# Hybrid layer step: convolution, pooling, memory attention and gated feed-forward

A Trainium2 kernel in Tile, and a series of changes to it. Each change is traced through the code, then its result is given.

All on-chip data lives in one SBUF tile `M` and one PSUM tile `P`; the code hands out fixed offsets and 2048-word slots, so a write and any other access to the same words are kept in program order. Weights and cached keys arrive as units: `emit_dma` loads raw halves, `convert_next` splits most of those not of kind "R" into an fp16 high and low part, and `pump` or `get` places most units in a slot. The convolution stage runs eight channel pairs through the Tensor engine, then 31 taps on the Vector engine (`conv_dve`) or on the Scalar and Pool engines (`conv_pool`), with a separate path for the samples. Layer norm (begun before it), output projection and residual norms follow in `natural_stage`, whose last steps overlap the start of the next stage. Attention over memory, pooling and the feed-forward part reuse the same `G0` area once earlier buffers there are dead.

## The inputs

The reference program's inputs, by name, type and shape:

~~~text
x_prompt: float32 [1, 512, 1024]
x_sample: float32 [8, 8, 1024]
mem_prompt: float32 [1, 256, 1024]
state_conv: float32 [1, 8, 30, 1024]
state_pool: float32 [1, 8, 15, 1024]
state_ffn: float32 [2, 8, 2, 5632]
cache_mem_k: float32 [2, 8, 256, 4, 256]
cache_mem_v: float32 [2, 8, 256, 4, 256]
norm_gains: float32 [2, 7, 1024]
a_w_in: float32 [1, 1024, 2048]
a_b_in: float32 [1, 2048]
a_w_dw: float32 [1, 31, 1024]
a_b_dw: float32 [1, 1024]
a_ln_g: float32 [1, 1024]
a_ln_b: float32 [1, 1024]
a_w_out: float32 [1, 1024, 1024]
a_b_out: float32 [1, 1024]
p_w_group: float32 [1, 4, 256, 256]
p_scale: float32 [1, 1024]
c_w_q: float32 [2, 1024, 1024]
c_w_kv: float32 [2, 1024, 2048]
c_w_o: float32 [2, 1024, 1024]
f_w_up: float32 [2, 1024, 5632]
f_w_dw: float32 [2, 3, 5632]
f_b_dw: float32 [2, 5632]
f_w_down: float32 [2, 2816, 1024]
~~~

## The kernel

This version passes the check below. Parts that the changes do not touch are left out, as marked.

~~~python
from collections import deque
from contextlib import ExitStack
import concourse.bass as bass
import concourse.tile as tile
from concourse import mybir
from concourse.masks import make_identity
F32 = mybir.dt.float32
F16 = mybir.dt.float16
AF = mybir.ActivationFunctionType
ALU = mybir.AluOpType
AX = mybir.AxisListType
D = 1024
SEQ = 512
NB = 8
NS = 8
TS = NB * NS
CW = 31
NMEM = 256
NH = 4
DFF = 2816
NFF = DFF // 128
POOLW = (2, 4, 8, 16)
PP = 15
RMS_EPS = 1e-6
LN_EPS = 1e-5
WS = 64.0
IWS = 1.0 / WS
GS = 8.0
PSC = 4096.0
EXT = 594
TAPN = 592
class Rot:
    def __init__(self, items):
        self.items, self.i = items, -1
    def __call__(self):
        self.i = (self.i + 1) % len(self.items)
        return self.items[self.i]
class Step:
    def __init__(self, tc, ctx, ins, outs):
        self.tc, self.nc, self.A, self.O = tc, tc.nc, ins, outs
        nw = 53200
        sb = ctx.enter_context(tc.tile_pool(name="sb", bufs=1))
        ps = ctx.enter_context(tc.tile_pool(name="ps", bufs=1, space=bass.MemoryType.PSUM))
        dr = ctx.enter_context(tc.tile_pool(name="dr", bufs=1, space=bass.MemoryType.DRAM))
        self.M = sb.tile([128, nw], F32, name="mem")
        self.P = ps.tile([128, 4096], F32, name="psum")
        self.KVD = dr.tile([2, 2, 2, 128, D], F32, name="kvd")
        off = 0
        def take(n):
            nonlocal off
            o, off = off, off + n
            return o
# ... lines 53 to 79 left out
    def f(self, off, n, P=128):
        return self.M[:P, off:off + n]
    def h(self, off, n16, P=128):
        return self.M[:P, off:off + n16 // 2].bitcast(F16)
    def bank(self, b, n=512, P=128):
        return self.P[:P, b * 512:b * 512 + n]
    def sc(self, n=1):
        i = self.small()
        if i + n > 88:
            self.small.i = n - 1
            i = 0
        else:
            self.small.i = i + n - 1
        return self.f(self.SM0 + i, n)
    def slot(self, key=None):
        if key and self.lent and key[0] in ("K", "V") and key[2] in self.lent_to:
            return self.lent.pop(0)
        if key and key[0] == "kv" and self.spare:
            return self.spare.popleft()
        assert self.free, "no slot"
        return self.free.popleft()
    def slot_off(self, s):
        if s >= 100:
            return s
        return self.R0 + 2048 * s
    def release(self, s):
        if s < 100:
            self.free.append(s)
        elif s in self.spares:
            self.spare.append(s)
    def mm(self, out, a, b, start, stop):
        self.nc.tensor.matmul(out, a, b, start=start, stop=stop)
    def tr(self, out, in_):
        P = in_.shape[0]
        self.nc.tensor.matmul(out, in_, self.ident[:P, :P], is_transpose=True, start=True, stop=True)
    def cp(self, out, in_, scale=1.0):
        self.nc.scalar.activation(out, in_, AF.Copy, scale=scale)
    def lo(self, out, src, hi, scale=1.0):
        self.nc.vector.scalar_tensor_tensor(out, src, scale, hi, op0=ALU.mult, op1=ALU.subtract)
    def build_units(self):
        A = self.A
        units = []
        def ws(name, w):
            v = w.rearrange("(k p) n -> p k n", p=128)
            def add(tag, c0):
                units.append(((name, tag), [v[:, 0:4, c0:c0 + 256], v[:, 4:8, c0:c0 + 256]], WS, None))
            return add
        def nat(name, w, nk):
            v = w.rearrange("(k p) n -> p k n", p=128)
            for j in range(nk // 2):
                units.append(((name, j), [v[:, 2 * j, :], v[:, 2 * j + 1, :]], WS, None))
        add = ws("in", A["a_w_in"][0])
        def kv(l, n):
            v = A["c_w_kv"][l].rearrange("(k p) n -> p k n", p=128)
            for g in range(2):
                units.append((("kv", l, n, g),
                              [v[:, 4 * g:4 * g + 2, n * 512:n * 512 + 512],
                               v[:, 4 * g + 2:4 * g + 4, n * 512:n * 512 + 512]], *((1.0, "R") if l == 0 else (WS, None))))
# ... lines 138 to 153 left out
            def smp(nm, src, b):
                v = src[l, b].rearrange("(t p) h d -> t p (h d)", p=128)
                units.append(((nm, l, b), [v[0], v[1]], 1.0, "T" if nm == "K" else None))
# ... lines 157 to 174 left out
    def emit_dma(self, upto):
        while self.n_dma < min(upto, 2 * len(self.units)):
            u, half = divmod(self.n_dma, 2)
            src = self.units[u][1][half]
            if self.units[u][3] == "R":
                if u not in self.direct:
                    return
                dst = self.f(self.direct[u] + half * 1024, 1024)
            else:
                self.rawat[self.n_dma] = self.rawq()
                dst = self.f(self.RAW0 + self.rawat[self.n_dma] * 1024, 1024)
            if len(src.shape) == 3:
                dst = dst.rearrange("p (a b) -> p a b", a=src.shape[1])
            elif len(src.shape) == 4:
                dst = dst.rearrange("p (a b c) -> p a b c", a=src.shape[1], b=src.shape[2])
            self.nc.sync.dma_start(dst, src)
            self.n_dma += 1
    def convert_next(self, off):
        key, _, scale, kind = self.units[self.n_cv]
        if key in self.after:
            self.nc.gpsimd.tensor_copy(self.h(off, 2)[:, 0:1], self.after[key])
        if key[0] in ("K", "V") and key[2] == "P":
            assert self.kv_done[key[1]]
        if kind == "R":
            n = 2 * self.n_cv + 1
# ... lines 200 to 202 left out
            self.n_cv += 1
            return key
        for half in range(2):
            n = 2 * self.n_cv + half
            self.emit_dma(n + 1)
            raw = self.f(self.RAW0 + self.rawat[n] * 1024, 1024)
            if kind is None:
                hi = self.h(off + half * 512, 1024)
                lo = self.h(off + 1024 + half * 512, 1024)
                self.cp(hi, raw, scale)
                if key[0] == "V" and (key[2], half) in self.VPOOL:
                    self.nc.gpsimd.tensor_tensor(lo, raw, hi, op=ALU.subtract)
                else:
                    self.lo(lo, raw, hi, scale)
            else:
                v = self.h(off, 4096).rearrange("p (s c m) -> p s c m", s=2, c=8)
                dst = [v[:, i, :, half * 128:half * 128 + 128] for i in range(2)]
                if key[2] in self.KPE:
                    self.split_T(raw, 128, *dst)
                else:
                    self.split_D(raw, self.turn_buf(), dst)
            self.emit_dma(n + 1 + self.ahead(n))
        self.n_cv += 1
        return key
    def ahead(self, n):
        m = n + 1 + self.NRAW
        for u in range((n + 1) // 2, min(m // 2 + 1, len(self.units))):
            key = self.units[u][0]
            if key[0] in ("K", "V") and key[2] == "P" and not self.kv_done[key[1]]:
                return max(0, 2 * u - (n + 1))
        return self.NRAW
    def pump(self, n=1):
        while n > 0 and self.n_cv < len(self.units):
            key = self.units[self.n_cv][0]
            if not self.free and not (key[0] == "kv" and self.spare) and not (self.lent and key[0] in ("K", "V") and key[2] in self.lent_to):
                return
            s = self.slot(key)
            self.have[self.convert_next(self.slot_off(s))] = s
            n -= 1
    def get(self, key):
        while key not in self.have:
            s = self.slot(self.units[self.n_cv][0])
            self.have[self.convert_next(self.slot_off(s))] = s
        return self.slot_off(self.have[key])
    def drop(self, key):
        self.release(self.have.pop(key))
    def gain(self, ap, o=None):
        if o is None:
            o = self.GAIN0 + self.gq() * D
        g = self.f(o, D)
        self.nc.sync.dma_start(g, ap.partition_broadcast(128))
        return g
    def rstd(self, ms, P, eps):
        a, r = self.sc(), self.sc()
        self.nc.gpsimd.tensor_scalar(a[:P], ms, 1.0, eps, op0=ALU.mult, op1=ALU.add)
        self.nc.gpsimd.tensor_tensor(r[:P], a[:P], self.mhalf[:P], op=ALU.pow)
        return r[:P]
    def post_norm(self, src, t, P, scale, g, tmp, add=None):
        x = self.f(self.X0 + t * D, D, P)
        tmp = tmp[:P]
        ms = self.sc()[:P]
        self.nc.scalar.activation(tmp, src, AF.Square, scale=1.0 / 32, accum_out=ms)
        r = self.rstd(ms, P, RMS_EPS * scale * scale)
        self.nc.vector.scalar_tensor_tensor(tmp, src, r, g[:P], op0=ALU.mult, op1=ALU.mult)
        (add or self.nc.vector).tensor_tensor(x, x, tmp, op=ALU.add)
    def pre_norm(self, x, P, g, h0):
        h0 = h0[:P]
        ms = self.sc()[:P]
        self.nc.scalar.activation(h0, x, AF.Square, scale=1.0 / 32, accum_out=ms)
        r = self.rstd(ms, P, RMS_EPS)
        self.nc.vector.scalar_tensor_tensor(h0, x, r, g[:P], op0=ALU.mult, op1=ALU.mult)
    def split_T(self, h0, P, hi, lo):
        for q in range(2):
            t = self.bank(self.trb()).rearrange("p (c m) -> p c m", c=4)
            for j in range(4):
                c = q * 4 + j
                self.tr(t[:, j, :P], h0[:P, c * 128:(c + 1) * 128])
            hh = hi[:, q * 4:q * 4 + 4]
            self.cp(hh, t[:, :, :P])
            self.nc.vector.tensor_tensor(lo[:, q * 4:q * 4 + 4], t[:, :, :P], hh, op=ALU.subtract)
    def split_D(self, src, o, dst):
        hi, lo = self.h(o, 1024), self.h(o + 512, 1024)
        self.cp(hi, src)
        self.nc.vector.tensor_tensor(lo, src, hi, op=ALU.subtract)
        self.nc.sync.dma_start_transpose(out=dst[0], in_=hi)
        self.nc.sync.dma_start_transpose(out=dst[1], in_=lo)
    def HT(self):
        return self.h(self.HT0, 8192).rearrange("p (c s m) -> p c s m", c=8, s=2)
    def HTs(self):
        return self.h(self.HT0 + 4096, 1024).rearrange("p (c s m) -> p c s m", c=8, s=2)
    def ht_views(self, t):
        if t < 4:
            v = self.HT()[:, :, :, t * 128:(t + 1) * 128]
        else:
            v = self.HTs()
        return v[:, :, 0, :], v[:, :, 1, :]
    def ws_prompt(self, out, off, c0, m0=0, m1=512):
        hi = self.h(off, 2048).rearrange("p (k n) -> p k n", k=8)
        lo = self.h(off + 1024, 2048).rearrange("p (k n) -> p k n", k=8)
        H = self.HT()
        o = out[:, m0:m1]
        for k in range(8):
            self.mm(o, hi[:, k, c0:c0 + 128], H[:, k, 0, m0:m1], k == 0, False)
            self.mm(o, hi[:, k, c0:c0 + 128], H[:, k, 1, m0:m1], False, False)
            self.mm(o, lo[:, k, c0:c0 + 128], H[:, k, 0, m0:m1], False, k == 7)
    def ws_sample(self, out, off, c0):
        hi = self.h(off, 2048).rearrange("p (k n) -> p k n", k=8)
        lo = self.h(off + 1024, 2048).rearrange("p (k n) -> p k n", k=8)
        H = self.HTs()
        for k in range(8):
            self.mm(out, hi[:, k, c0:c0 + 128], H[:, k, 0], k == 0, False)
            self.mm(out, hi[:, k, c0:c0 + 128], H[:, k, 1], False, False)
            self.mm(out, lo[:, k, c0:c0 + 128], H[:, k, 0], False, k == 7)
    def ws_both(self, outp, outs, off, c0):
        hi = self.h(off, 2048).rearrange("p (k n) -> p k n", k=8)
        lo = self.h(off + 1024, 2048).rearrange("p (k n) -> p k n", k=8)
        H, S = self.HT(), self.HTs()
# ... lines 320 to 328 left out
    def nat_w(self, off, kk):
        return (self.h(off + kk * 512, 1024), self.h(off + 1024 + kk * 512, 1024))
    def nat_prompt(self, acc, act, woff, nk, hook=None):
        for k in range(nk):
            if k == nk - 1 and hook:
# ... lines 334 to 342 left out
            for n in range(2):
                self.mm(acc[:, n * 512:n * 512 + 512], a, wh[:, n * 512:n * 512 + 512], False, en)
    def nat_last(self, acc, act, woff, nk, half):
        for n in range(2):
            c = slice(n * 512, n * 512 + 512)
# ... lines 348 to 353 left out
            half(n)
    def nat_sample(self, acc, act, woff, nk, order=None, hooks=None):
        order = order or list(range(nk))
        for i, k in enumerate(order):
# ... lines 358 to 366 left out
    def fold(self, acc, tmp, out):
        self.cp(tmp[:64], acc[64:128])
        self.nc.vector.tensor_tensor(out[:64], acc[:64], tmp[:64], op=ALU.add)
    def natural_stage(self, act_p, act_s, woff, nk, chain, fin, tmps, pre=None, post=None,
                      order=None, hooks=None):
        hook = None
        for t in range(4):
            if pre:
                pre(t)
            acc = self.bank(self.acc(), 1024)
            self.nat_prompt(acc, lambda k, s: act_p(t, k, s), woff, nk, hook)
            chain(t, 128, acc)
            hook = (lambda t=t: fin(t))
            if post:
                post(t)
        if pre:
            pre(4)
        acc = self.bank(self.acc(), 1024)
        if hooks:
            hooks = {i: (lambda n=n: hook() if n == "fin3" else n()) for i, n in hooks.items()}
        self.nat_sample(acc, act_s, woff, nk, order, hooks)
        self.fold(acc, tmps[0], tmps[1])
        return hook, (lambda: chain(4, 64, tmps[1][:64])), (lambda: fin(4))
    def q_fin(self, h0, bufs):
        def fin(t):
            hi, lo = self.ht_views(t)
            if t < self.NFD:
                self.split_D(h0, bufs(), (hi, lo))
            else:
                self.split_T(h0, 128 if t < 4 else TS, hi, lo)
        return fin
    def start(self):
# ... lines 399 to 402 left out
        def later(*a):
            todo.append(a)
        st = self.slot()
        so = self.slot_off(st)
        r0 = 0
        for nm, n in (("a_b_in", 16), ("a_b_dw", 8), ("a_ln_g", 8), ("a_ln_b", 8)):
# ... lines 409 to 428 left out
        def load_x(t):
            nc.sync.dma_start(self.f(self.X0 + t * D, D), A["x_prompt"][0, t * 128:(t + 1) * 128, :])
        for o in self.SORD:
            if o == "g":
                g0 = self.gain(A["norm_gains"][0, 0])
            elif o == "w":
                self.emit_dma(self.n_dma + 1)
            elif o == "4":
                nc.sync.dma_start(self.f(self.X0 + 4 * D, D, TS), A["x_sample"].rearrange("b s d -> (b s) d"))
            else:
                load_x(int(o))
        for a in todo:
            nc.sync.dma_start(*a)
        self.cst = self.slot()
        cso = self.slot_off(self.cst)
        for i in range(2):
            nc.sync.dma_start(self.f(cso + i * D, D)[:120],
                              A["state_conv"][0, i * 4:i * 4 + 4].rearrange("b r d -> (b r) d"))
        self.ident = self.f(self.ID0, 128)
        make_identity(nc, self.ident)
        self.mhalf = self.f(self.SM0 + 88, 1)
        nc.gpsimd.memset(self.mhalf, -0.5)
        self.psc = self.f(self.SM0 + 89, 1)
        nc.gpsimd.memset(self.psc, PSC)
        self.b_in = lambda c: self.f(self.PA0 + c, 1)
        self.b_dw = lambda c: self.f(self.PA0 + 16 + c, 1)
        self.ln_g = lambda c: self.f(self.PA0 + 24 + c, 1)
        self.ln_b = lambda c: self.f(self.PA0 + 32 + c, 1)
        self.w_dw = lambda k, c: self.f(self.PA0 + 40 + k * 8 + c, 1)
        self.w_dw4 = lambda k, c: self.f(self.PA0 + 40 + k * 8 + c, 4)
        self.b_dw4 = lambda c: self.f(self.PA0 + 16 + c, 4)
        h0 = [self.f(self.T0 + i * D, D) for i in range(4)]
        h0.append(self.f(self.ST0, D))
        self.trb = Rot([4, 5, 6, 7])
        def fin(t):
            hi, lo = self.ht_views(t)
            self.split_T(h0[t], 128 if t < 4 else TS, hi, lo)
        for t in range(5):
            P = 128 if t < 4 else TS
            self.pre_norm(self.f(self.X0 + t * D, D, P), P, g0, h0[t])
            fin(t)
        for bl, dst, n in ((blocks, self.PA0, 304), (blocks2, self.PF0, 352)):
            tb = self.bank(self.trb())
            c = 0
            for o, m in bl:
                self.tr(tb[:, c:c + m], self.f(o, 128)[:m])
                c += m
            self.cp(self.f(dst, n), tb[:, :n])
        self.release(st)
    def fw(self, l, k, c):
        return self.f(self.PF0 + l * 176 + k * 44 + c, 1)
    def fb(self, l, c):
        return self.f(self.PF0 + l * 176 + 132 + c, 1)
    def mem_load(self):
        self.ms = self.slot()
        mo = self.slot_off(self.ms)
        for t in range(2):
            self.nc.sync.dma_start(self.f(mo + t * D, D), self.A["mem_prompt"][0, t * 128:(t + 1) * 128, :])
# ... lines 487 to 516 left out
    def mem_r(self, l, t):
        return self.f(self.SM0 + 90 + 2 * l + t, 1)
    def kv_part(self, l, n):
        nc = self.nc
        s, v = self.mts[l]
        o = self.f(self.slot_off(self.kvs) + (n % 2) * 1024, 1024).rearrange("p (t n) -> p t n", t=2)
        for t in range(2):
            acc = self.bank(self.kvb())
            ts = slice(t * 128, t * 128 + 128)
            for k in range(8):
# ... lines 527 to 534 left out
                self.mm(acc, v[:, k, 1, ts], wh, False, k == 7)
            self.cp(o[:, t], acc, self.mem_r(l, t))
        self.drop(("kv", l, n, 0))
        self.drop(("kv", l, n, 1))
        dst = self.O[5 + n // 2][l, 0].rearrange("(t p) h d -> p t (h d)", p=128)
        nc.sync.dma_start(dst[:, :, n % 2 * 512:n % 2 * 512 + 512], o)
        kd = self.KVD[l, n // 2].rearrange("t p n -> p t n")
        nc.sync.dma_start(kd[:, :, n % 2 * 512:n % 2 * 512 + 512], o)
        if n == 3:
            self.kv_done[l] = True
            self.release(s)
            if l == 1:
                self.release(self.kvs)
    LATE = 100
    ASEQ = "P0 S0 P1 S1 S2 T0 P2 S3 T1 S4 P3 V0 S5 T2 S6 S7"
    QP = ((0, 0, 0, 2, 1, 1, 1, 1, 2, 1, 1, 1, 2), (2, 1, 1, 1, 1, 0, 0, 0, 2, 1, 1, 1, 2))
    ES = (1,)
    SORD = "0gw1w234w"
    PB = 2
    QG = ()
    HK = (8, 14, 20)
    KG = ((1, 0), (1, 1), (2, 0), (2, 1), (3, 0), (3, 1))
    KGC = 6
    BLK = ((0, 512),)
    SMA = ()
    SMP = ()
    XA = ()
    XO = ()
    VPOOL = ()
    NFD = 4
    LT = (0, 1)
    SPV = ((0, 1), (2, 3, 4, 5), (6, 7), ())
    VP = 2
    GATE = ()
    TD = ""
    SP = (0,) * 8
    CP = (1,) * 5
    KV_TAIL = 4
    KPE = ("P", 0, 2, 4, 6)
    POOL_PROD = ()
    LATE_S = 20
    DK = 4
    S_ACT = 4
    FRESH_DVE = False
    PLAN = {0: (("d", 0),), 1: (("p", 1),), 2: (("d", 2),), 3: (("p", 3),), 4: (("d", 4),), 5: (("p", 5),),
            6: (("d", 6),), 7: (("d", 7), ("x",), ("s",))}
    def conv_module(self, l):
        nc, A = self.nc, self.A
        PE_ = self.f(self.G0, 8 * 606).rearrange("p (c n) -> p c n", c=8)
        SE_ = self.f(self.G0 + 4848, 8 * 304).rearrange("p (c b n) -> p c b n", c=8, b=8)
        CT = self.f(self.G0 + 8576, 4096).rearrange("p (c n) -> p c n", c=8)
        CTs = self.f(self.G0 + 8064, 512).rearrange("p (c n) -> p c n", c=8)
        CMP = PE_[:, :, 542:606]
        nc.gpsimd.memset(PE_[:, :, 0:30], 0.0)
        self.mts = {}
        self.kvb = Rot([0, 1, 2, 3])
        self.trb = Rot([6])
        pbanks = Rot([self.bank(5), self.bank(7)])
        pslot = self.slot()
        po = self.slot_off(pslot)
        prods = Rot([self.f(po + i * 512, 512) for i in range(4)]
                    + [self.f(self.T0 + 3328, 512), self.f(self.T0 + 3840, 512)])
        sprod_at = (self.ST0, self.ST0 + 512, self.T0 + 2304, self.T0 + 2816)
        sprods = Rot([self.f(o, 512) for o in sprod_at])
        def conv_dve(cs):
            bk = [pbanks() for _ in cs]
            for b, c in zip(bk, cs):
                nc.vector.tensor_scalar(b, PE_[:, c, 0:512], self.w_dw(0, c), self.b_dw(c), op0=ALU.mult, op1=ALU.add)
            for k in range(1, CW):
                for b, c in zip(bk, cs):
                    o = b if k < CW - 1 else CT[:, c]
                    nc.vector.scalar_tensor_tensor(o, PE_[:, c, k:k + 512], self.w_dw(k, c), b,
                                                   op0=ALU.mult, op1=ALU.add)
        def conv_pool(c):
            if c in self.POOL_PROD:
                nc.gpsimd.tensor_scalar(CT[:, c], PE_[:, c, 0:512], self.w_dw(0, c), self.b_dw(c),
                                        op0=ALU.mult, op1=ALU.add)
            else:
                nc.scalar.activation(CT[:, c], PE_[:, c, 0:512], AF.Identity, scale=self.w_dw(0, c), bias=self.b_dw(c))
            for k in range(1, CW):
                pr = prods()
                if c in self.POOL_PROD:
                    nc.gpsimd.tensor_scalar(pr, PE_[:, c, k:k + 512], self.w_dw(k, c), 1.0, op0=ALU.mult, op1=ALU.mult)
                else:
                    self.cp(pr, PE_[:, c, k:k + 512], self.w_dw(k, c))
                nc.gpsimd.tensor_tensor(CT[:, c], CT[:, c], pr, op=ALU.add)
        sv = CTs.rearrange("p c (b s) -> p c b s", b=8)
        def w8(k, n):
            return self.f(self.PA0 + 40 + k * 8, 8).unsqueeze(2).unsqueeze(3).to_broadcast([128, 8, 8, n])
        def prefix_s(ks):
            for o in sprod_at:
                nc.gpsimd.tensor_copy(self.f(o, 1), CT[:, 7, 511:512])
            for k in ks:
                n = min(8, 30 - k)
                pr = sprods().rearrange("p (c b s) -> p c b s", c=8, b=8)[:, :, :, :n]
                a = self.S_ACT
                nc.vector.tensor_tensor(pr[:, a:], SE_[:, a:, :, k:k + n], w8(k, n)[:, a:], op=ALU.mult)
                for c in range(a):
                    self.cp(pr[:, c], SE_[:, c, :, k:k + n], self.w_dw(k, c))
                if k == 0:
                    b = self.f(self.PA0 + 16, 8).unsqueeze(2).unsqueeze(3).to_broadcast([128, 8, 8, 8])
                    nc.gpsimd.tensor_tensor(sv, pr, b, op=ALU.add)
                else:
                    nc.gpsimd.tensor_tensor(sv[:, :, :, :n], sv[:, :, :, :n], pr, op=ALU.add)
        def fresh_s():
            e = nc.vector if self.FRESH_DVE else nc.gpsimd
            for k in range(CW - 8, CW):
                n = 30 - k
                pr = sprods().rearrange("p (c b s) -> p c b s", c=8, b=8)[:, :, :, n:]
                e.tensor_tensor(pr, SE_[:, :, :, 30:30 + 8 - n], w8(k, 8 - n), op=ALU.mult)
                e.tensor_tensor(sv[:, :, :, n:], sv[:, :, :, n:], pr, op=ALU.add)
        KIND = {"d": lambda *c: conv_dve(c), "p": conv_pool, "s": fresh_s, "x": lambda: prefix_s(range(CW - 1))}
        def pair(p):
            j, c0 = p // 2, (p % 2) * 128
            acc = self.bank(2 * (p % self.PB), 1024)
            sm = self.bank(4)[:, (p % 2) * 128:(p % 2) * 128 + 128]
            og = self.get(("in", ("g", j)))
            if p == 0:
                for m0, m1 in self.BLK:
                    self.ws_prompt(acc[:, 512:1024], og, c0, m0, m1)
                self.ws_sample(sm[:, 64:128], og, c0)
            else:
                self.ws_both(acc[:, 512:1024], sm[:, 64:128], og, c0)
            oa = self.get(("in", ("a", j)))
            self.ws_both(acc[:, 0:512], sm[:, 0:64], oa, c0)
            if p % 2:
                self.drop(("in", ("a", j)))
                self.drop(("in", ("g", j)))
            ua = self.f(self.T0 + (p % 2) * 1152, 576)
            sg = self.f(self.T0 + (p % 2) * 1152 + 576, 576)
            nc.scalar.activation(sg[:, 0:512], acc[:, 512:1024], AF.Sigmoid, scale=IWS, bias=self.b_in(8 + p))
            nc.scalar.activation(ua[:, 0:512], acc[:, 0:512], AF.Identity, scale=IWS, bias=self.b_in(p))
            nc.scalar.activation(sg[:, 512:576], sm[:, 64:128], AF.Sigmoid, scale=IWS, bias=self.b_in(8 + p))
            nc.scalar.activation(ua[:, 512:576], sm[:, 0:64], AF.Identity, scale=IWS, bias=self.b_in(p))
            nc.vector.tensor_tensor(PE_[:, p, 30:606], ua, sg, op=ALU.mult)
            self.cp(SE_[:, p, :, 30:38], CMP[:, p].rearrange("p (b s) -> p b s", b=8))
            with self.tc.high_priority(offset=-self.LATE if p < 7 else 0):
                for job in self.PLAN.get(p, ()):
                    KIND[job[0]](*job[1:])
        def state_turn():
            so = self.slot_off(self.cst)
            for i in range(2):
                for q in range(2):
                    t = self.bank(self.trb()).rearrange("p (c m) -> p c m", c=4)
                    for j in range(4):
                        c = q * 4 + j
                        self.tr(t[:, j, :120], self.f(so + i * D + c * 128, 128)[:120])
                    self.cp(SE_[:, q * 4:q * 4 + 4, i * 4:i * 4 + 4, 0:30],
                            t[:, :, :120].rearrange("p c (b r) -> p c b r", b=4))
            self.release(self.cst)
        pair(0)
        self.pump(2)
        state_turn()
        pair(1)
        self.pump(1)
        self.mem_load()
        for p in range(2, 8):
            pair(p)
            if p == 6:
                self.mem_turn()
# ... lines 695 to 697 left out
        self.pump(2)
        nslot = self.slot()
        no = self.slot_off(nslot)
        for i, n in ((0, 30), (1, 64)):
            o = self.f(no + i * D, D)
            for q in range(2):
                t = self.bank(self.trb())
                for j in range(4):
                    c = q * 4 + j
                    self.tr(t[:n, j * 128:(j + 1) * 128], PE_[:, c, 512:542] if i == 0 else CMP[:, c])
                self.cp(o[:n, q * 512:(q + 1) * 512], t[:n])
            if i == 0:
                nc.sync.dma_start(self.O[2][0, 0], o[:30])
            else:
                for b in range(NB):
                    nc.sync.dma_start(self.O[7][0, b, 22:30], o[b * 8:b * 8 + 8])
        nc.sync.dma_start(self.O[7][0, :, 0:22], A["state_conv"][0, :, 8:30])
        self.release(nslot)
        parts = deque((a, n) for a in range(2) for n in range(4))
        def kv_pump():
            while self.units[self.n_cv][0][0] == "kv" and (self.spare or self.free):
                self.pump(1)
        def kv_next():
            if parts:
                self.kv_part(*parts.popleft())
                kv_pump()
                for _ in range(2):
                    if self.units[self.n_cv][0][0] == "aout":
                        self.pump(1)
        for _ in range(8 - self.KV_TAIL):
            kv_next()
        self.release(pslot)
        self.smb, self.trb = Rot([4, 5]), Rot([6, 7])
        CS = self.h(self.G0, 8192).rearrange("p (c s m) -> p c s m", c=8, s=2)
        CSs = self.h(self.G0 + 4096, 1024).rearrange("p (c s m) -> p c s m", c=8, s=2)
        n0s = [self.f(self.G0 + 4608 + i * D, D) for i in range(2)]
        bb = self.f(self.G0 + 6656, D)
        s0 = self.f(self.T0, 2 * D)
        tmp, tmp2, h0 = self.f(self.T0 + 2 * D, D), self.f(self.T0 + 3 * D, D), self.f(self.ST0, D)
        def ln_a(t):
            P = 128 if t < 4 else TS
            n0 = n0s[t % 2]
            acc = self.bank(4, 1024)
            for c in range(8):
                self.tr(acc[:P, c * 128:(c + 1) * 128], CT[:, c, t * 128:(t + 1) * 128] if t < 4 else CTs[:, c])
            bs = self.sc(12)[:P]
            mv = self.sc(2)[:P]
            for q in range(2):
                nc.vector.bn_stats(bs[:, q * 6:q * 6 + 6], acc[:P, q * 512:q * 512 + 512])
            nc.vector.bn_aggr(mv, bs)
            r = self.rstd(mv[:, 1:2], P, LN_EPS)
            nmr = self.sc()[:P]
            nc.vector.scalar_tensor_tensor(nmr, mv[:, 0:1], -1.0, r, op0=ALU.mult, op1=ALU.mult)
            nc.scalar.activation(n0[:P], acc[:P], AF.Identity, scale=r, bias=nmr)
        def ln_b(ts):
            n = len(ts)
            P = 128 if ts[0] < 4 else TS
            v = s0.rearrange("p (c m) -> p c m", c=8)[:, :, :n * P]
            dst = CS[:, :, :, ts[0] * 128:ts[0] * 128 + n * 128] if ts[0] < 4 else CSs
            for q in range(4):
                tb = self.bank(self.trb()).rearrange("p (c m) -> p c m", c=2)
                for j in range(2):
                    c = q * 2 + j
                    for i, t in enumerate(ts):
                        self.tr(tb[:, j, i * P:i * P + P], n0s[t % 2][:P, c * 128:(c + 1) * 128])
                    nc.scalar.activation(v[:, c], tb[:, j, :n * P], AF.Silu, scale=self.ln_g(c), bias=self.ln_b(c))
                cs = slice(q * 2, q * 2 + 2)
                self.cp(dst[:, cs, 0, :], v[:, cs], GS)
                self.lo(dst[:, cs, 1, :], v[:, cs], dst[:, cs, 0, :], GS)
        ln_a(0)
        ln_a(1)
        kv_next()
        nc.sync.dma_start(bb, A["a_b_out"][0].partition_broadcast(128))
        gp = self.gain(A["norm_gains"][l, 1])
        gn = self.gain(A["norm_gains"][l, 2])
        ln_b((0, 1))
        kv_next()
        while parts:
            kv_next()
        assert len(self.spare) == 2
        self.spare.clear()
        self.spares = ()
        offs = {j: self.get(("aout", j)) for j in range(4)}
        def chain(t, P, src):
            nc.vector.scalar_tensor_tensor(tmp2[:P], bb[:P], WS * GS, src, op0=ALU.mult, op1=ALU.add)
            self.post_norm(tmp2[:P], t, P, WS * GS, gp, tmp, nc.gpsimd if t in self.XA else None)
            self.pre_norm(self.f(self.X0 + t * D, D, P), P, gn, h0)
        bufs = Rot([self.G0 + 8704 + i * D for i in range(3)])
        def pre(t):
            if t == 0:
                ln_a(2)
                ln_a(3)
            if t == 1:
                ln_b((2, 3))
            if t == 2:
                ln_a(4)
            if t == 3:
                ln_b((4,))
        for j in self.QG:
            self.after[(("q", 0), j)] = CSs[:, 7, 1, 63:64]
        pend = self.natural_stage(lambda t, k, s: CS[:, k, s, t * 128:(t + 1) * 128],
                                  lambda k: CSs[:, k].rearrange("p s m -> p (s m)"),
                                  lambda j: offs[j], 8, chain, self.q_fin(h0, bufs), (tmp, tmp2), pre)
        for j in range(4):
            self.drop(("aout", j))
        self.trb = Rot([6, 7])
        return pend
    def attention(self, l, pend):
        nc, A = self.nc, self.A
        fin3, chain4, fin4 = pend
        QT = self.h(self.G0, 8192).rearrange("p (c s m) -> p c s m", c=8, s=2)
        self.turn_buf = Rot([self.G0 + 4096 + i * D for i in range(4)])
        OT = self.h(self.G0 + 4096, 8192).rearrange("p (c s m) -> p c s m", c=8, s=2)
        QB = self.h(self.G0 + 8192, 8 * 1088)
        def q_eval_p(m, bk):
            hi = QT[:, m, 0]
            self.cp(hi, self.bank(bk), IWS)
            self.lo(QT[:, m, 1], self.bank(bk), hi, IWS)
        def q_eval_s(m, sm):
            v = QB[:, m * 1088:(m + 1) * 1088].rearrange("p (b n) -> p b n", n=136)
            src = sm[:, 0:64].rearrange("p (b s) -> p b s", b=8)
            self.cp(v[:, :, 0:8], src, IWS)
            self.lo(v[:, :, 64:72], src, v[:, :, 0:8], IWS)
        def q_off(m):
            return self.get((("q", l), m // 2)), (m % 2) * 128
        def q_s(m):
            sm = self.bank(self.smb())
            self.ws_sample(sm[:, 0:64], *q_off(m))
            q_eval_s(m, sm)
        QP = self.QP[l]
        early = None
        if l in self.ES:
            early = self.slot()
            late, self.turn_buf = self.turn_buf, Rot([self.slot_off(early) + i * D for i in range(2)])
        for m in range(4):
            self.ws_prompt(self.bank(m), *q_off(m), 0, 384)
            if m == 0:
                fin3()
                chain4()
            self.pump(QP[m])
        fin4()
        if early is not None:
            self.release(early)
            self.turn_buf = late
        if l in self.GATE:
            for i in range(4):
                nc.gpsimd.tensor_copy(self.h(self.turn_buf(), 2)[:, 0:1], self.HTs()[:, 7, 1, 63:64])
        for m in range(4):
            self.ws_prompt(self.bank(m), *q_off(m), 384, 512)
            q_eval_p(m, m)
            self.pump(QP[4 + m])
        self.ffn_state_load(l)
        for i in range(8):
            nc.gpsimd.memset(self.f(self.G0 + 8192 + i * 544, 544), 0.0)
        self.ffn_state_turn()
        for m in range(4, 8):
# ... lines 854 to 863 left out
        def k_views(off):
            return (self.h(off, 2048).rearrange("p (c m) -> p c m", c=8),
                    self.h(off + 1024, 2048).rearrange("p (c m) -> p c m", c=8))
        ss = self.bank(0, 1024)
        abk = Rot([2])
        self.trb = Rot([6, 7, 4, 5])
        pbuf = [self.f(self.T0, D), self.f(self.T0 + D, D)]
        PT = self.h(self.T0 + 2 * D, 4096).rearrange("p (c s m) -> p c s m", c=8, s=2)
        def softmax(s, p, P, t):
            mx, nb, sm, rc = (self.sc(4)[:P] for _ in range(4))
            nc.vector.tensor_reduce(mx, s.rearrange("p (h m) -> p h m", h=NH), axis=AX.X, op=ALU.max)
            nc.vector.tensor_scalar(nb, mx, -1.0 / 16, None, op0=ALU.mult)
            for h in range(NH):
                nc.scalar.activation(p[:, h * 256:(h + 1) * 256], s[:, h * 256:(h + 1) * 256], AF.Exp,
# ... lines 878 to 912 left out
        def p_T(t):
            p = pbuf[t % 2]
            r = slice((t % 2) * 128, (t % 2) * 128 + 128)
            if str(t) in self.TD:
                self.split_D(p, self.HT0 + t * D, [PT[:, :, s, r] for s in range(2)])
            else:
                self.split_T(p, 128, PT[:, :, 0, r], PT[:, :, 1, r])
# ... lines 920 to 997 left out
        def chain(t, P, src):
            self.post_norm(src, t, P, WS * GS, gp, tmp, nc.gpsimd if t in self.XO else None)
            self.pre_norm(self.f(self.X0 + t * D, D, P), P, gn, h0)
            self.pump(self.CP[t])
        def pre(t):
            if t == 1:
                if "V1" not in self.ASEQ:
                    pv(1)
                self.drop(("V", l, "P"))
                sample_pT()
                self.pump(self.VP)
                for b in self.SPV[0]:
                    sample_pv(b)
                    self.pump(1)
                self.lent = []
            elif t > 1:
                for b in self.SPV[t - 1]:
                    sample_pv(b)
                    self.pump(1)
# ... lines 1017 to 1024 left out
    def ffn_state_load(self, l):
        nc, A = self.nc, self.A
        self.fst = self.slot()
        so = self.slot_off(self.fst)
        v = A["state_ffn"][l].rearrange("b r (c k) -> c (b r) k", k=128)
        for g in range(6):
            n = min(8, 44 - g * 8)
            nc.sync.dma_start(self.f(so + g * 128, 128)[:n * 16], v[g * 8:g * 8 + n])
# ... lines 1033 to 1043 left out
    def Gp(self):
        return self.h(self.G0, 4 * 22 * 256).rearrange("p (t k s m) -> p t k s m", t=4, k=NFF, s=2)
    def Gs(self):
        return self.h(self.G0 + 4 * 2816, NFF * 128).rearrange("p (k s m) -> p k s m", k=NFF, s=2)
    def ffn(self, l, pend):
# ... lines 1049 to 1057 left out
        def evac_p(p, acc):
            e = ext[p % 2]
            self.cp(e[:, :, 2:514], acc.rearrange("p (g n) -> p g n", g=2), IWS)
        def process(p, sm):
            e, c = ext[p % 2], cb[p % 2]
            es = e[:, :, 514:594].rearrange("p g (b s) -> p g b s", s=10)
# ... lines 1064 to 1112 left out
        def u_off(p, g):
            return self.get((("up", l), (("g", "v")[g], p // 2))), (p % 2) * 128
        def u_drop(p):
            if p % 2:
                for g in "gv":
                    self.drop((("up", l), (g, p // 2)))
        accs = [self.bank(self.acc(), 1024) for _ in range(2)]
        def u_p(p, g, m0=0, m1=512):
            self.ws_prompt(accs[p % 2][:, g * 512:(g + 1) * 512], *u_off(p, g), m0, m1)
        def u_s(p):
            sm = self.bank(self.smb())
            for g in range(2):
                self.ws_sample(sm[:, g * 64:(g + 1) * 64], *u_off(p, g))
            return sm
# ... lines 1127 to 1188 left out
        def fin(t):
            if l == 0:
                self.pool_T(t, (h0, h1)[t % 2], (h1, h0)[t % 2])
# ... lines 1192 to 1197 left out
        if l == 1:
# ... lines 1199 to 1209 left out
            ms = self.sc(2)
            def half(n):
                c = slice(n * 512, n * 512 + 512)
                nc.scalar.activation(h0[:, c], acc[:, c], AF.Square, scale=1.0 / 32, accum_out=ms[:, n:n + 1])
# ... lines 1214 to 1232 left out
    def pool_band(self, o):
# ... lines 1234 to 1236 left out
        BS = self.f(o + 1024, 60).rearrange("p (w n) -> p w n", w=4)
        BP = self.f(o + 1084, 256).rearrange("p (w n) -> p w n", w=4)
        BN = self.f(o + 1340, 256).rearrange("p (w n) -> p w n", w=4)
        self.band = (B0, B1, BS, BP, BN)
        def keep(ap, pattern, base, cm):
            nc.gpsimd.affine_select(out=ap, in_=ap, pattern=pattern, compare_op=ALU.is_ge, fill=0.0,
                                    base=base, channel_multiplier=cm)
# ... lines 1244 to 1266 left out
    def pt_views(self, t):
        o = self.G0 + t * 2816
        if t < 4:
            v = self.h(o, 2048).rearrange("p (c s m) -> p c s m", c=8, s=2)
        else:
            v = self.h(o, 1024).rearrange("p (c s m) -> p c s m", c=8, s=2)
        return v
    def pool_T(self, t, h0, hprev):
        nc = self.nc
        B0, B1, BS, BP, BN = self.band
        P = 128 if t < 4 else TS
# ... lines 1278 to 1312 left out
        def wlo(g):
            return wl0[:, g] if g < 3 else wl1
# ... lines 1315 to 1353 left out
        def turn(t):
            hi, lo = self.ht_views(t)
            self.split_T(self.f(seg(t, 0), D), 128 if t < 4 else TS, hi, lo)
# ... lines 1357 to 1370 left out
        def rest():
            fin4()
            self.pool_product(4)
# ... lines 1374 to 1383 left out
def hybrid_step(tc, ins, outs):
    with ExitStack() as ctx:
        if True:
            Step(tc, ctx, ins, outs).body()
_INS = ['x_prompt', 'x_sample', 'mem_prompt', 'state_conv', 'state_pool', 'state_ffn', 'cache_mem_k', 'cache_mem_v',
        'norm_gains', 'a_w_in', 'a_b_in', 'a_w_dw', 'a_b_dw', 'a_ln_g', 'a_ln_b', 'a_w_out', 'a_b_out',
        'p_w_group', 'p_scale', 'c_w_q', 'c_w_kv', 'c_w_o', 'f_w_up', 'f_w_dw', 'f_b_dw', 'f_w_down']
_OUTS = [((1, 512, 1024), 'float32'), ((8, 8, 1024), 'float32'), ((1, 1, 30, 1024), 'float32'),
# ... lines 1392 to 1394 left out
def kernel(**inputs):
# ... lines 1396 to 1402 left out
    for name in _INS:
        a = _np.ascontiguousarray(inputs[name])
        arrays[f"in_{name}_dram"] = a
        ins[name] = nc.dram_tensor(f"in_{name}_dram", a.shape, _mybir.dt.from_np(a.dtype), kind="ExternalInput").ap()
    for i, (shape, dtype) in enumerate(_OUTS):
        dt = _mybir.dt.from_np(_np.dtype(dtype))
        outs.append(nc.dram_tensor(f"out_{i}_dram", shape, dt, kind="ExternalOutput").ap())
# ... lines 1410 to 1414 left out
~~~

## The check

Each version is built for the chip and then run in the instruction-level simulator with its race detector on. The run must end, and the outputs must be finite and agree with the reference within bounds. A version can fail by a data race (a PSUM bank conflict among them), a semaphore race, a deadlock, NaN or inf, wrong values, a read of memory that it has not written, or a refusal by the build. The simulator fills memory that was never written with NaN and refuses most reads of bytes that still belong to an earlier tile. Tile gives a tile its slot at its first write; tiles of one tag take their slots in the order in which the code first writes them, while other ready work may be reordered; a deadlock over slots is found when the kernel is built.

## Change 1, to the kernel above

~~~diff
--- before.py
+++ after.py
@@ -595,6 +595,7 @@
         prods = Rot([self.f(po + i * 512, 512) for i in range(4)]
                     + [self.f(self.T0 + 3328, 512), self.f(self.T0 + 3840, 512)])
         sprod_at = (self.ST0, self.ST0 + 512, self.T0 + 2304, self.T0 + 2816)
+        n0s = [self.f(o, D) for o in (self.G0 + 4848, self.G0 + 5872, po, po + D, self.G0 + 4848)]
         sprods = Rot([self.f(o, 512) for o in sprod_at])
         def conv_dve(cs):
             bk = [pbanks() for _ in cs]
@@ -622,8 +623,6 @@
         def w8(k, n):
             return self.f(self.PA0 + 40 + k * 8, 8).unsqueeze(2).unsqueeze(3).to_broadcast([128, 8, 8, n])
         def prefix_s(ks):
-            for o in sprod_at:
-                nc.gpsimd.tensor_copy(self.f(o, 1), CT[:, 7, 511:512])
             for k in ks:
                 n = min(8, 30 - k)
                 pr = sprods().rearrange("p (c b s) -> p c b s", c=8, b=8)[:, :, :, :n]
~~~

The change removes the four `nc.gpsimd.tensor_copy` writes at the head of `prefix_s` and adds an early `n0s` list over parts of `G0` and the `po` slot. Two things are to be checked: whether every `sprods` element that the `CTs` sums read is written in the same step without those copies, and whether `ln_a` and `ln_b` use an `n0s` whose buffers hold no live data.

In `prefix_s` the view `pr` is `[128, 8, 8, n]` with `n = min(8, 30 - k)`. With `S_ACT = 4`, `nc.vector.tensor_tensor(pr[:, a:], ...)` writes channels 4 to 7 and the `self.cp(pr[:, c], ...)` loop writes channels 0 to 3. The Pool add then reads exactly that `pr`. In `fresh_s` the product fills all of its `pr` before the add reads it. The removed copies wrote only word 0 of each buffer, which the products for k = 0 to 3 overwrite, so no sum took a value from them.

The new `n0s` is bound early, but `ln_a` and `ln_b` look the name up when they are called. The first call, `ln_a(0)`, comes after `n0s = [self.f(self.G0 + 4608 + i * D, D) for i in range(2)]` has rebound it. Those buffers span G0+4608 to G0+6656, between the end of `CSs` and the start of `bb`. `pair(7)` and the `nslot` transposes have already read `PE_` and `SE_` below them. `ln_a(2)` refills buffer 0 after `ln_b((0, 1))`, and `ln_a(4)` after `ln_b((2, 3))`. The early list is never used.

Verdict: it passes the check.

Result: the version passed the check.

## Change 2, to the kernel above

~~~diff
--- before.py
+++ after.py
@@ -577,7 +577,7 @@
     S_ACT = 4
     FRESH_DVE = False
     PLAN = {0: (("d", 0),), 1: (("p", 1),), 2: (("d", 2),), 3: (("p", 3),), 4: (("d", 4),), 5: (("p", 5),),
-            6: (("d", 6),), 7: (("d", 7), ("x",), ("s",))}
+            6: (("d", 6),), 7: (("d", 7),)}
     def conv_module(self, l):
         nc, A = self.nc, self.A
         PE_ = self.f(self.G0, 8 * 606).rearrange("p (c n) -> p c n", c=8)
@@ -594,7 +594,8 @@
         po = self.slot_off(pslot)
         prods = Rot([self.f(po + i * 512, 512) for i in range(4)]
                     + [self.f(self.T0 + 3328, 512), self.f(self.T0 + 3840, 512)])
-        sprod_at = (self.ST0, self.ST0 + 512, self.T0 + 2304, self.T0 + 2816)
+        sprod_at = (self.G0 + 7280, self.T0 + 4096)
+        n0s = [self.f(o, D) for o in (self.G0 + 4608, self.G0 + 5632, po, po + D)]
         sprods = Rot([self.f(o, 512) for o in sprod_at])
         def conv_dve(cs):
             bk = [pbanks() for _ in cs]
@@ -623,7 +624,7 @@
             return self.f(self.PA0 + 40 + k * 8, 8).unsqueeze(2).unsqueeze(3).to_broadcast([128, 8, 8, n])
         def prefix_s(ks):
             for o in sprod_at:
-                nc.gpsimd.tensor_copy(self.f(o, 1), CT[:, 7, 511:512])
+                nc.gpsimd.tensor_copy(self.f(o, 1), n0s[3][:, 0:1])
             for k in ks:
                 n = min(8, 30 - k)
                 pr = sprods().rearrange("p (c b s) -> p c b s", c=8, b=8)[:, :, :, :n]
@@ -631,19 +632,18 @@
                 nc.vector.tensor_tensor(pr[:, a:], SE_[:, a:, :, k:k + n], w8(k, n)[:, a:], op=ALU.mult)
                 for c in range(a):
                     self.cp(pr[:, c], SE_[:, c, :, k:k + n], self.w_dw(k, c))
-                if k == 0:
-                    b = self.f(self.PA0 + 16, 8).unsqueeze(2).unsqueeze(3).to_broadcast([128, 8, 8, 8])
-                    nc.gpsimd.tensor_tensor(sv, pr, b, op=ALU.add)
-                else:
-                    nc.gpsimd.tensor_tensor(sv[:, :, :, :n], sv[:, :, :, :n], pr, op=ALU.add)
+                nc.gpsimd.tensor_tensor(sv[:, :, :, :n], sv[:, :, :, :n], pr, op=ALU.add)
         def fresh_s():
-            e = nc.vector if self.FRESH_DVE else nc.gpsimd
-            for k in range(CW - 8, CW):
+            new = SE_[:, :, :, 30:38]
+            nc.vector.tensor_tensor(sv, new, w8(CW - 1, 8), op=ALU.mult)
+            for k in range(CW - 8, CW - 1):
                 n = 30 - k
-                pr = sprods().rearrange("p (c b s) -> p c b s", c=8, b=8)[:, :, :, n:]
-                e.tensor_tensor(pr, SE_[:, :, :, 30:30 + 8 - n], w8(k, 8 - n), op=ALU.mult)
-                e.tensor_tensor(sv[:, :, :, n:], sv[:, :, :, n:], pr, op=ALU.add)
-        KIND = {"d": lambda *c: conv_dve(c), "p": conv_pool, "s": fresh_s, "x": lambda: prefix_s(range(CW - 1))}
+                v = sprods().rearrange("p (c b s) -> p c b s", c=8, b=8)[:, :, :, n:]
+                nc.vector.tensor_tensor(v, new[:, :, :, :8 - n], w8(k, 8 - n), op=ALU.mult)
+                nc.vector.tensor_tensor(sv[:, :, :, n:], sv[:, :, :, n:], v, op=ALU.add)
+            b = self.f(self.PA0 + 16, 8).unsqueeze(2).unsqueeze(3).to_broadcast([128, 8, 8, 8])
+            nc.vector.tensor_tensor(sv, sv, b, op=ALU.add)
+        KIND = {"d": lambda *c: conv_dve(c), "p": conv_pool}
         def pair(p):
             j, c0 = p // 2, (p % 2) * 128
             acc = self.bank(2 * (p % self.PB), 1024)
@@ -726,18 +726,16 @@
                         self.pump(1)
         for _ in range(8 - self.KV_TAIL):
             kv_next()
-        self.release(pslot)
         self.smb, self.trb = Rot([4, 5]), Rot([6, 7])
         CS = self.h(self.G0, 8192).rearrange("p (c s m) -> p c s m", c=8, s=2)
         CSs = self.h(self.G0 + 4096, 1024).rearrange("p (c s m) -> p c s m", c=8, s=2)
-        n0s = [self.f(self.G0 + 4608 + i * D, D) for i in range(2)]
-        bb = self.f(self.G0 + 6656, D)
+        bb = self.f(self.G0 + 11648, D)
         s0 = self.f(self.T0, 2 * D)
         tmp, tmp2, h0 = self.f(self.T0 + 2 * D, D), self.f(self.T0 + 3 * D, D), self.f(self.ST0, D)
         def ln_a(t):
             P = 128 if t < 4 else TS
-            n0 = n0s[t % 2]
-            acc = self.bank(4, 1024)
+            n0 = n0s[t % 4]
+            acc = self.bank((4, 2)[t % 2], 1024)
             for c in range(8):
                 self.tr(acc[:P, c * 128:(c + 1) * 128], CT[:, c, t * 128:(t + 1) * 128] if t < 4 else CTs[:, c])
             bs = self.sc(12)[:P]
@@ -759,13 +757,16 @@
                 for j in range(2):
                     c = q * 2 + j
                     for i, t in enumerate(ts):
-                        self.tr(tb[:, j, i * P:i * P + P], n0s[t % 2][:P, c * 128:(c + 1) * 128])
+                        self.tr(tb[:, j, i * P:i * P + P], n0s[t % 4][:P, c * 128:(c + 1) * 128])
                     nc.scalar.activation(v[:, c], tb[:, j, :n * P], AF.Silu, scale=self.ln_g(c), bias=self.ln_b(c))
                 cs = slice(q * 2, q * 2 + 2)
                 self.cp(dst[:, cs, 0, :], v[:, cs], GS)
                 self.lo(dst[:, cs, 1, :], v[:, cs], dst[:, cs, 0, :], GS)
-        ln_a(0)
-        ln_a(1)
+        self.kvb = Rot([0, 1])
+        for t in range(4):
+            ln_a(t)
+        fresh_s()
+        prefix_s(range(CW - 1))
         kv_next()
         nc.sync.dma_start(bb, A["a_b_out"][0].partition_broadcast(128))
         gp = self.gain(A["norm_gains"][l, 1])
@@ -782,13 +783,11 @@
             nc.vector.scalar_tensor_tensor(tmp2[:P], bb[:P], WS * GS, src, op0=ALU.mult, op1=ALU.add)
             self.post_norm(tmp2[:P], t, P, WS * GS, gp, tmp, nc.gpsimd if t in self.XA else None)
             self.pre_norm(self.f(self.X0 + t * D, D, P), P, gn, h0)
-        bufs = Rot([self.G0 + 8704 + i * D for i in range(3)])
+        bufs = Rot([self.G0 + 8576 + i * D for i in range(3)])
         def pre(t):
-            if t == 0:
-                ln_a(2)
-                ln_a(3)
             if t == 1:
                 ln_b((2, 3))
+                self.release(pslot)
             if t == 2:
                 ln_a(4)
             if t == 3:
~~~

The change moves the sample convolution behind four `ln_a` calls, runs `fresh_s` on the Vector engine, and relocates `n0s`, `sprod_at`, `bb` and `bufs`. Two things are to be checked: whether enough slots stay free while `pslot` is held until `pre(1)`, and whether `SE_` still holds its inputs when `fresh_s` and `prefix_s` read it after `ln_a` has written `n0s`.

The loop `for _ in range(8 - self.KV_TAIL)` runs four `kv_part` calls with `pslot` held, and the fourth, (0, 3), returns its `mts` slot through `self.release(s)`, so the last four have one slot more. Before `offs` asks for the four `aout` units, both `mts` slots, `kvs` and `nslot` have been released. Those are four slots, so holding `pslot` costs nothing needed.

`SE_` spans G0+4848 to G0+7280, 304 words a channel. `n0s[0]` is G0+4608 to G0+5632 and `n0s[1]` ends at G0+6656. The loop `for t in range(4): ln_a(t)` stands ahead of `fresh_s()` and `prefix_s(range(CW - 1))`. The closing activation of `ln_a(0)` therefore writes over `SE_` words 0 to 783, and that of `ln_a(1)` over words 784 to 1807: channels 0 to 4 whole and 288 of 304 words of channel 5.

Program order is kept, so `fresh_s` and `prefix_s` multiply normalized prompt rows by the taps. `CTs` is wrong in six channels, and `ln_a(4)` spreads that over each whole sample row. Prompt rows come from `CT` and stay right.

Verdict: it gives wrong values.

Result: the version gave wrong values.

~~~text
output 0 (1, 512, 1024): relative error 2.523e-06 (under 2e-2 is asked for); farthest at (0, 498, 52): 0.9941385388374329 for 0.9941734075546265
output 1 (8, 8, 1024): relative error 8.944e-01 (under 2e-2 is asked for); farthest at (2, 7, 281): 6.571156024932861 for -5.068644046783447
output 2 (1, 1, 30, 1024): relative error 5.581e-07 (under 2e-2 is asked for); farthest at (0, 0, 18, 227): -2.235133409500122 for -2.2351365089416504
output 3 (1, 1, 15, 1024): relative error 1.858e-06 (under 2e-2 is asked for); farthest at (0, 0, 6, 62): -0.6988131403923035 for -0.6988215446472168
output 4 (2, 1, 2, 5632): relative error 2.135e-06 (under 2e-2 is asked for); farthest at (1, 0, 1, 4675): 1.9884536266326904 for 1.988464117050171
[cut]
~~~

## Change 3, to the kernel above

This one passes the check and is taken as given; a later change starts from it.

~~~diff
--- before.py
+++ after.py
@@ -216,11 +216,7 @@
                     self.lo(lo, raw, hi, scale)
             else:
                 v = self.h(off, 4096).rearrange("p (s c m) -> p s c m", s=2, c=8)
-                dst = [v[:, i, :, half * 128:half * 128 + 128] for i in range(2)]
-                if key[2] in self.KPE:
-                    self.split_T(raw, 128, *dst)
-                else:
-                    self.split_D(raw, self.turn_buf(), dst)
+                self.split_D(raw, self.turn_buf(), [v[:, i, :, half * 128:half * 128 + 128] for i in range(2)])
             self.emit_dma(n + 1 + self.ahead(n))
         self.n_cv += 1
         return key
@@ -570,7 +566,6 @@
     SP = (0,) * 8
     CP = (1,) * 5
     KV_TAIL = 4
-    KPE = ("P", 0, 2, 4, 6)
     POOL_PROD = ()
     LATE_S = 20
     DK = 4
@@ -594,7 +589,7 @@
         po = self.slot_off(pslot)
         prods = Rot([self.f(po + i * 512, 512) for i in range(4)]
                     + [self.f(self.T0 + 3328, 512), self.f(self.T0 + 3840, 512)])
-        sprod_at = (self.ST0, self.ST0 + 512, self.T0 + 2304, self.T0 + 2816)
+        sprod_at = (self.G0 + 7280, self.T0 + 4096)
         sprods = Rot([self.f(o, 512) for o in sprod_at])
         def conv_dve(cs):
             bk = [pbanks() for _ in cs]
@@ -647,7 +642,7 @@
         def pair(p):
             j, c0 = p // 2, (p % 2) * 128
             acc = self.bank(2 * (p % self.PB), 1024)
-            sm = self.bank(4)[:, (p % 2) * 128:(p % 2) * 128 + 128]
+            sm = self.bank((4, 6)[p % 2])
             og = self.get(("in", ("g", j)))
             if p == 0:
                 for m0, m1 in self.BLK:
@@ -726,12 +721,11 @@
                         self.pump(1)
         for _ in range(8 - self.KV_TAIL):
             kv_next()
-        self.release(pslot)
         self.smb, self.trb = Rot([4, 5]), Rot([6, 7])
         CS = self.h(self.G0, 8192).rearrange("p (c s m) -> p c s m", c=8, s=2)
         CSs = self.h(self.G0 + 4096, 1024).rearrange("p (c s m) -> p c s m", c=8, s=2)
-        n0s = [self.f(self.G0 + 4608 + i * D, D) for i in range(2)]
-        bb = self.f(self.G0 + 6656, D)
+        n0s = [self.f(po + i * D, D) for i in range(2)]
+        bb = self.f(self.G0 + 11648, D)
         s0 = self.f(self.T0, 2 * D)
         tmp, tmp2, h0 = self.f(self.T0 + 2 * D, D), self.f(self.T0 + 3 * D, D), self.f(self.ST0, D)
         def ln_a(t):
@@ -767,7 +761,6 @@
         ln_a(0)
         ln_a(1)
         kv_next()
-        nc.sync.dma_start(bb, A["a_b_out"][0].partition_broadcast(128))
         gp = self.gain(A["norm_gains"][l, 1])
         gn = self.gain(A["norm_gains"][l, 2])
         ln_b((0, 1))
@@ -782,17 +775,19 @@
             nc.vector.scalar_tensor_tensor(tmp2[:P], bb[:P], WS * GS, src, op0=ALU.mult, op1=ALU.add)
             self.post_norm(tmp2[:P], t, P, WS * GS, gp, tmp, nc.gpsimd if t in self.XA else None)
             self.pre_norm(self.f(self.X0 + t * D, D, P), P, gn, h0)
-        bufs = Rot([self.G0 + 8704 + i * D for i in range(3)])
+        bufs = Rot([self.G0 + 8576 + i * D for i in range(3)])
         def pre(t):
             if t == 0:
                 ln_a(2)
                 ln_a(3)
+                nc.sync.dma_start(bb, A["a_b_out"][0].partition_broadcast(128))
             if t == 1:
                 ln_b((2, 3))
             if t == 2:
                 ln_a(4)
             if t == 3:
                 ln_b((4,))
+                self.release(pslot)
         for j in self.QG:
             self.after[(("q", 0), j)] = CSs[:, 7, 1, 63:64]
         pend = self.natural_stage(lambda t, k, s: CS[:, k, s, t * 128:(t + 1) * 128],
~~~

## Change 4, to the kernel above

~~~diff
--- before.py
+++ after.py
@@ -216,11 +216,7 @@
                     self.lo(lo, raw, hi, scale)
             else:
                 v = self.h(off, 4096).rearrange("p (s c m) -> p s c m", s=2, c=8)
-                dst = [v[:, i, :, half * 128:half * 128 + 128] for i in range(2)]
-                if key[2] in self.KPE:
-                    self.split_T(raw, 128, *dst)
-                else:
-                    self.split_D(raw, self.turn_buf(), dst)
+                self.split_T(raw, 128, *[v[:, i, :, half * 128:half * 128 + 128] for i in range(2)])
             self.emit_dma(n + 1 + self.ahead(n))
         self.n_cv += 1
         return key
@@ -433,6 +429,12 @@
                 g0 = self.gain(A["norm_gains"][0, 0])
             elif o == "w":
                 self.emit_dma(self.n_dma + 1)
+            elif o == "C":
+                self.cst = self.slot()
+                cso = self.slot_off(self.cst)
+                for i in range(2):
+                    nc.sync.dma_start(self.f(cso + i * D, D)[:120],
+                                      A["state_conv"][0, i * 4:i * 4 + 4].rearrange("b r d -> (b r) d"))
             elif o == "4":
                 nc.sync.dma_start(self.f(self.X0 + 4 * D, D, TS), A["x_sample"].rearrange("b s d -> (b s) d"))
             else:
@@ -570,7 +572,6 @@
     SP = (0,) * 8
     CP = (1,) * 5
     KV_TAIL = 4
-    KPE = ("P", 0, 2, 4, 6)
     POOL_PROD = ()
     LATE_S = 20
     DK = 4
~~~

The change turns every K unit with `split_T`, deletes `KPE`, and adds a "C" branch to the `SORD` loop that takes `cst` and loads `state_conv`. Two things are to be checked: whether the `trb` banks that `split_T` uses hold no live data at each K conversion, and whether `start` takes and loads the `cst` slot exactly once.

Each half of a K unit calls `split_T` once. Per `q` it takes one bank from `trb`, fills its 512 columns with four 128-column transposes, and reads it back by `self.cp` and the Vector subtraction inside the same call. All four carry `start=True`; the Trainium skill's page "PSUM — Partial Sum Buffer" states that this clears written bits, not data, and that four transposes packed in a bank are fine because nothing accumulates. `conv_module` leaves `trb` at banks 6 and 7, while the `q` sums sit in banks 0 to 3 and `smb` in 4 and 5. Once `trb` is `Rot([6, 7, 4, 5])`, `ss` holds banks 0 and 1 and `abk` banks 2 and 3. A unit draws four banks, so a rotation of two or four ends where it began and the other `trb` users keep their banks.

`SORD` is "0gw1w234w", which has no "C", so the new branch is never entered. The one `self.cst = self.slot()` that runs follows the `todo` loop and issues both `state_conv` loads. `state_turn` reads that slot and releases it once.

Verdict: it passes the check.

Result: the version passed the check.

## Change 5, on top of change 4

~~~diff
--- before.py
+++ after.py
@@ -441,11 +441,6 @@
                 load_x(int(o))
         for a in todo:
             nc.sync.dma_start(*a)
-        self.cst = self.slot()
-        cso = self.slot_off(self.cst)
-        for i in range(2):
-            nc.sync.dma_start(self.f(cso + i * D, D)[:120],
-                              A["state_conv"][0, i * 4:i * 4 + 4].rearrange("b r d -> (b r) d"))
         self.ident = self.f(self.ID0, 128)
         make_identity(nc, self.ident)
         self.mhalf = self.f(self.SM0 + 88, 1)
@@ -551,7 +546,7 @@
     ASEQ = "P0 S0 P1 S1 S2 T0 P2 S3 T1 S4 P3 V0 S5 T2 S6 S7"
     QP = ((0, 0, 0, 2, 1, 1, 1, 1, 2, 1, 1, 1, 2), (2, 1, 1, 1, 1, 0, 0, 0, 2, 1, 1, 1, 2))
     ES = (1,)
-    SORD = "0gw1w234w"
+    SORD = "0gw1w23C4w"
     PB = 2
     QG = ()
     HK = (8, 14, 20)
@@ -572,6 +567,7 @@
     SP = (0,) * 8
     CP = (1,) * 5
     KV_TAIL = 4
+    KPE = ("P", 0, 2, 4, 6)
     POOL_PROD = ()
     LATE_S = 20
     DK = 4
@@ -807,7 +803,6 @@
         nc, A = self.nc, self.A
         fin3, chain4, fin4 = pend
         QT = self.h(self.G0, 8192).rearrange("p (c s m) -> p c s m", c=8, s=2)
-        self.turn_buf = Rot([self.G0 + 4096 + i * D for i in range(4)])
         OT = self.h(self.G0 + 4096, 8192).rearrange("p (c s m) -> p c s m", c=8, s=2)
         QB = self.h(self.G0 + 8192, 8 * 1088)
         def q_eval_p(m, bk):
@@ -826,10 +821,6 @@
             self.ws_sample(sm[:, 0:64], *q_off(m))
             q_eval_s(m, sm)
         QP = self.QP[l]
-        early = None
-        if l in self.ES:
-            early = self.slot()
-            late, self.turn_buf = self.turn_buf, Rot([self.slot_off(early) + i * D for i in range(2)])
         for m in range(4):
             self.ws_prompt(self.bank(m), *q_off(m), 0, 384)
             if m == 0:
@@ -837,12 +828,6 @@
                 chain4()
             self.pump(QP[m])
         fin4()
-        if early is not None:
-            self.release(early)
-            self.turn_buf = late
-        if l in self.GATE:
-            for i in range(4):
-                nc.gpsimd.tensor_copy(self.h(self.turn_buf(), 2)[:, 0:1], self.HTs()[:, 7, 1, 63:64])
         for m in range(4):
             self.ws_prompt(self.bank(m), *q_off(m), 384, 512)
             q_eval_p(m, m)
~~~

The change loads `cst` through a "C" entry in `SORD`, drops the later load, restores `KPE`, and removes `turn_buf`, the `early` slot and the `GATE` copies from `attention`. Two things are to be checked: whether no remaining path reads `turn_buf`, and whether `pump`, with no `early` slot held, still leaves a free slot for `ffn_state_load`.

In the version it starts from, `convert_next` turns every K unit with `split_T`, so it draws no `turn_buf`. The `split_D` callers left are `q_fin`, which passes `bufs()`, and `p_T`, which passes `self.HT0 + t * D`. The `GATE` loop, the other reader, goes in this diff. `KPE` comes back without a reader. `SORD` has one "C", which takes `cst` and issues both loads; the later pair is gone, so `state_turn` still finds one filled slot.

For `l == 1`, `QP` asks `pump` for 2, 1, 1 and 1 units before `fin4()` and for 1 after it, ahead of `ffn_state_load`. In the version it starts from, `early` returns between the two loops. Had it blocked a pump, `early` would have been the only free slot, the pump after `fin4()` would have taken it, and `self.fst = self.slot()` would have met its assert. That code builds, so all six requests were served with a slot left over. Without `early` the same six are asked for, and as many slots remain for `fst`. Layer 0 never took `early`, since `ES = (1,)`.

Verdict: it passes the check.

Result: the version passed the check.

## Change 6, on top of change 3

~~~diff
--- before.py
+++ after.py
@@ -571,8 +571,8 @@
     DK = 4
     S_ACT = 4
     FRESH_DVE = False
-    PLAN = {0: (("d", 0),), 1: (("p", 1),), 2: (("d", 2),), 3: (("p", 3),), 4: (("d", 4),), 5: (("p", 5),),
-            6: (("d", 6),), 7: (("d", 7), ("x",), ("s",))}
+    PLAN = {0: (("d", 0),), 1: (("p", 1),), 2: (("d", 2),), 3: (("p", 3),), 4: (("d", 4),), 5: (("d", 5),),
+            6: (("d", 6),), 7: (("e", 7), ("s",))}
     def conv_module(self, l):
         nc, A = self.nc, self.A
         PE_ = self.f(self.G0, 8 * 606).rearrange("p (c n) -> p c n", c=8)
@@ -589,7 +589,7 @@
         po = self.slot_off(pslot)
         prods = Rot([self.f(po + i * 512, 512) for i in range(4)]
                     + [self.f(self.T0 + 3328, 512), self.f(self.T0 + 3840, 512)])
-        sprod_at = (self.G0 + 7280, self.T0 + 4096)
+        sprod_at = (self.ST0, self.ST0 + 512, self.T0 + 2304, self.T0 + 2816)
         sprods = Rot([self.f(o, 512) for o in sprod_at])
         def conv_dve(cs):
             bk = [pbanks() for _ in cs]
@@ -638,7 +638,41 @@
                 pr = sprods().rearrange("p (c b s) -> p c b s", c=8, b=8)[:, :, :, n:]
                 e.tensor_tensor(pr, SE_[:, :, :, 30:30 + 8 - n], w8(k, 8 - n), op=ALU.mult)
                 e.tensor_tensor(sv[:, :, :, n:], sv[:, :, :, n:], pr, op=ALU.add)
-        KIND = {"d": lambda *c: conv_dve(c), "p": conv_pool, "s": fresh_s, "x": lambda: prefix_s(range(CW - 1))}
+        wsp = self.h(self.G0 + 7280, 496).rearrange("p (s k c) -> p s k c", s=2, k=CW)
+        idh = self.h(self.G0 + 7528, 128)
+        wall = self.f(self.PA0 + 40, 248).rearrange("p (k c) -> p k c", k=CW)
+        self.cp(idh, self.ident)
+        self.cp(wsp[:, 0], wall, WS)
+        self.lo(wsp[:, 1], wall, wsp[:, 0], WS)
+        diag = {}
+        def diag_build(c):
+            ds = self.slot()
+            parts = [self.h(self.slot_off(ds), 4096), CT[:, 5:8].rearrange("p c n -> p (c n)").bitcast(F16),
+                     self.h(self.G0 + 7592, 768)]
+            for i, (k0, k1) in enumerate(((0, 16), (16, 28), (28, 31))):
+                v = parts[i][:, :(k1 - k0) * 256].rearrange("p (s k n) -> p s k n", s=2, n=128)
+                for sp in range(2):
+                    for k in range(k0, k1, self.DK):
+                        n = min(self.DK, k1 - k)
+                        nc.gpsimd.tensor_tensor(v[:, sp, k - k0:k - k0 + n], idh.unsqueeze(1).to_broadcast([128, n, 128]),
+                                                wsp[:, sp, k:k + n, c].unsqueeze(2).to_broadcast([128, n, 128]),
+                                                op=ALU.mult)
+                for k in range(k0, k1):
+                    diag[k] = (v[:, 0, k - k0], v[:, 1, k - k0])
+            diag["slot"] = ds
+        def conv_pe(c):
+            xs = self.h(self.T0, 1084).rearrange("p (s n) -> p s n", s=2)
+            self.cp(xs[:, 0], PE_[:, c, 0:542])
+            nc.vector.tensor_tensor(xs[:, 1], PE_[:, c, 0:542], xs[:, 0], op=ALU.subtract)
+            acc = self.bank(0)
+            for k in range(CW):
+                dh, dl = diag[k]
+                self.mm(acc, dh, xs[:, 0, k:k + 512], k == 0, False)
+                self.mm(acc, dh, xs[:, 1, k:k + 512], False, False)
+                self.mm(acc, dl, xs[:, 0, k:k + 512], False, k == CW - 1)
+            nc.scalar.activation(CT[:, c], acc, AF.Identity, scale=IWS, bias=self.b_dw(c))
+            self.release(diag["slot"])
+        KIND = {"d": lambda *c: conv_dve(c), "p": conv_pool, "s": fresh_s, "e": conv_pe, "x": lambda: prefix_s(range(CW - 1))}
         def pair(p):
             j, c0 = p // 2, (p % 2) * 128
             acc = self.bank(2 * (p % self.PB), 1024)
@@ -679,7 +713,10 @@
             self.release(self.cst)
         pair(0)
         self.pump(2)
+        diag_build(7)
         state_turn()
+        with self.tc.high_priority(offset=-self.LATE_S):
+            prefix_s(range(CW - 1))
         pair(1)
         self.pump(1)
         self.mem_load()
@@ -761,6 +798,7 @@
         ln_a(0)
         ln_a(1)
         kv_next()
+        nc.sync.dma_start(bb, A["a_b_out"][0].partition_broadcast(128))
         gp = self.gain(A["norm_gains"][l, 1])
         gn = self.gain(A["norm_gains"][l, 2])
         ln_b((0, 1))
@@ -780,7 +818,6 @@
             if t == 0:
                 ln_a(2)
                 ln_a(3)
-                nc.sync.dma_start(bb, A["a_b_out"][0].partition_broadcast(128))
             if t == 1:
                 ln_b((2, 3))
             if t == 2:
~~~

The change computes channel 7 on the Tensor engine from matrices made by `diag_build`, moves channel 5 to `conv_dve`, runs `prefix_s` earlier, and moves the `bb` load ahead of `ln_b((0, 1))`. Two things are to be checked: whether the matrices in `CT[:, 5:8]` stay intact until `conv_pe(7)` reads them, and whether `CT[:, 6:8]` stays intact until `ln_a(3)` reads it.

`diag_build(7)` runs after `pair(0)` and puts taps 16 to 27 into `CT[:, 5:8]` as fp16, ordered by part, tap and column. `CT[:, 5]` holds the high parts of taps 16 to 23; `CT[:, 6]` those of taps 24 to 27 and the low parts of 16 to 19. `PLAN` then runs ("d", 5) in `pair(5)` and ("d", 6) in `pair(6)`, and the last tap of `conv_dve` writes fp32 sums to `CT[:, c]`. ("e", 7) comes only in `pair(7)`.

Program order holds, so `conv_pe(7)` reads those sums as weights. Taps 0 to 15 come from the slot and are intact. At k = 16, `dh` is the first 64 words of `CT[:, 5]`. The low half of an fp32 word is mantissa bits, and one with bits 10 to 14 all set reads as a non-finite fp16, so the stationary operand carries NaN.

`CT[:, 6:8]` is a second fault: the `bb` load at G0+11648 now precedes `ln_a(2)` and `ln_a(3)`. It is met later, because that load waits for `ln_a(0)` to read `CT[:, 7]`, which `conv_pe(7)` must first write.

Verdict: it produces NaN or inf.

Result: the version produced NaN or inf.

~~~text
NonfiniteError: the PE array's copy of I-1655's weights has 222 nan elements, 1.35498046875%
~~~
